# A change to a kernel

A Trainium2 kernel in raw Bass. Each change is traced through the code before it is run; then its result is given, and at the end why.

## The inputs

From the reference program:

~~~python
D_MODEL = 1024
BATCH = 1
SEQ = 512
DEPTH = 2
GRID_W = 64
CHUNK = 128
EPS = 1e-6
MIX_WIDTH = D_MODEL
RET_HEADS = 8
RET_DH = (MIX_WIDTH // 2) // RET_HEADS
RET_WIDTH = RET_HEADS * RET_DH
ROPE_BASE = 10000.0
NA_HEADS = 8
NA_DH = (MIX_WIDTH // 2) // NA_HEADS
NA_WIDTH = NA_HEADS * NA_DH
NA_WIN_R = 8
NA_WIN_C = 16
NA_QBLK = 16
AB_IN_DIM = 4 * RET_WIDTH + 3 * NA_WIDTH
SSD_INNER = 2 * D_MODEL
SSD_HEADDIM = 64
SSD_HEADS = SSD_INNER // SSD_HEADDIM
SSD_GROUPS = 4
SSD_HPG = SSD_HEADS // SSD_GROUPS
SSD_STATE = 128
SSD_CONV = 5
SSD_XBC = SSD_INNER + 2 * SSD_GROUPS * SSD_STATE
SSD_IN_DIM = SSD_INNER + SSD_XBC + 2 * SSD_HEADS
FFN_DIM = 2816
FFN_CONV = 3
N_EVEN = (DEPTH + 1) // 2
N_ODD = DEPTH // 2
CHUNK_2 = 64
N_MIXERS = 4
N_A = len(range(0, DEPTH, N_MIXERS))
N_B = len(range(1, DEPTH, N_MIXERS))
N_C = len(range(2, DEPTH, N_MIXERS))
N_D = len(range(3, DEPTH, N_MIXERS))
Q_BLOCK = 128
MLA_HEADS = 16
MLA_NOPE = 64
MLA_ROPE = 32
MLA_V = 64
def setup_inputs(seed=0):
    out = dict(first_inputs(seed))
    for name, value in second_inputs(seed + 1).items():
        if name != "x":
            out[name + "_2"] = value
    return out
def setup_inputs(seed=0):
    import zlib
    import numpy as np
    out = dict(_drawn_inputs(seed))
    spreads = {}
    factors = {'c_conv_b': 2.952,
     'norm_mix_2': 6.07,
     'norm_ffn_2': 3.682,
     'mla_q_norm_2': 8.0,
     'mla_kv_norm_2': 8.0,
     'mla_q_gain_2': 8.0,
     'mla_k_gain_2': 8.0,
     'mlstm_head_norm_2': 8.0}
    for name, (base, spread) in spreads.items():
        noise = np.random.default_rng([zlib.crc32(name.encode()), seed]).standard_normal(out[name].shape)
        drawn = base * np.exp(spread * noise) if base else spread * noise
        out[name] = __import__('jax').numpy.asarray(drawn.astype(out[name].dtype))
    for name, factor in factors.items():
        out[name] = (out[name] * factor).astype(out[name].dtype)
    return out
~~~

## The kernel

This version passes the check below. Parts that the changes do not touch are left out, as marked.

~~~python
import math
from contextlib import ExitStack
import numpy as np
import concourse.bass as bass
from concourse import mybir
F32 = mybir.dt.float32
F32R = mybir.dt.float32r
ALU = mybir.AluOpType
ACT = mybir.ActivationFunctionType
AX = mybir.AxisListType
P = 128
SEQ = 512
DM = 1024
KT = DM // P
NT = SEQ // P
EPS = 1e-6
HD = 64
BLOCK = 8 * P
RET_HEADS = 8
NA_HEADS = 8
GRID_W = 64
ROWS = SEQ // GRID_W
WIN_R, WIN_C, QBLK = 8, 16, 16
# ... lines 24 to 26 left out
MLA_HEADS, MLA_QK, MLA_NOPE, MLA_ROPE = 16, 96, 64, 32
Q_RANK, KV_RANK = 384, 256
ML_HEADS = 4
GATE_CAP = 15.0
# ... lines 31 to 36 stand in the diff
          ("up1", 44), ("down1", 22), ("mla_d", 6), ("mla_q", 6), ("mla_kv", 4),
          ("mla_o", 8), ("mlp_up0", 32), ("mlp_down0", 32), ("ml_in", 25), ("ml_out", 8),
          ("mlp_up1", 32), ("mlp_down1", 32)]
FIRST = {}
_at = 0
for _name, _n in STREAM:
    FIRST[_name] = _at
    _at += _n
NBLOCKS = _at
# ... lines 46 to 60 left out
RPB_READ = 48 * 15
# ... lines 62 to 101 left out
class At:
    def __init__(self, base, r=None, step=4):
        self.base, self.r, self.step = base, r, step
    def __add__(self, k):
        return At(self.base + k, self.r, self.step)
    def half(self):
        return At(self.base // 2, self.r, self.step // 2)
    def quarter(self):
        return At(self.base // 4, self.r, self.step // 4)
    def value(self, mult=1, plus=0):
        b = self.base * mult + plus
        return b if self.r is None else self.r * (self.step * mult) + b
def tiles(eng, lo, hi, group=4):
    trips = (hi - lo) // group
    if trips >= 2:
        with eng.Fori(0, trips) as r:
            for c in range(group):
                yield At(lo + c, r, group)
        lo += trips * group
    for m in range(lo, hi):
        yield At(m)
def build(nc, A, stop=None):
    with ExitStack() as ctx:
        sems = {}
        def sem(name):
            if name not in sems:
                sems[name] = ctx.enter_context(nc.semaphore(name))
            return sems[name]
# ... lines 130 to 132 left out
        def place(name, n, dt=F32, at=None):
            if at is None:
                at = top[0]
                top[0] += (n + 7) // 8 * 8
            assert at + n <= words, (name, at, n, words)
            return nc.alloc_sbuf_tensor_at(name, [P, n], dt, offset=base_byte + 4 * at), at
        xT, _ = place("xT", KT * SEQ)
        wraw, w_at = place("wraw", 4 * BLOCK)
        wlo, _ = place("wlo", 4 * BLOCK, F32R, at=w_at)
        whi, _ = place("whi", 4 * BLOCK, F32R)
        hnhi, hn_at = place("hnhi", KT * SEQ, F32R)
        hnlo, _ = place("hnlo", KT * SEQ, F32R)
        ahi, a_at = place("ahi", 2 * SEQ, F32R)
# ... lines 146 to 152 stand in the diff
        arena_n = words - top[0]
        arena, arena_at = place("arena", arena_n)
# ... lines 155 to 160 stand in the diff
            if isinstance(m, At):
                if m.r is None:
                    m = m.base
                else:
                    return arena[lo:hi, bass.ds(m.value(SEQ), SEQ)]
            return arena[lo:hi, m * SEQ:(m + 1) * SEQ]
        def col(name, i=0, lo=0, hi=P):
            if isinstance(i, At):
                if i.r is not None:
                    return cols[lo:hi, bass.ds(i.value(1, COL[name]), 1)]
                i = i.base
            return cols[lo:hi, COL[name] + i:COL[name] + i + 1]
        def xt(m):
            return xT[:, m * SEQ:(m + 1) * SEQ]
# ... lines 175 to 191 left out
        def const(v, lo=0, hi=P):
            i = CONSTS[v]
            return stats[lo:hi, i:i + 1]
        def ordered(name):
            steps = [0]
            def step(eng, instruction):
                steps[0] += 1
                instruction.then_inc(sem(name), 1)
# ... lines 200 to 205 stand in the diff
                         A["w"][bass.ds(i.value(), 1), :, :] if i.r is not None else A["w"][i.base:i.base + 1])\
                .then_inc(sem(f"w_loaded{slot}"), 16)
        def sp_stream(sp):
            sp_load(sp, At(2))
            sp_load(sp, At(3))
            rows = FIRST["c_in"] + 17
            for i in map(At, range(4, 32)):
                sp.wait_ge(sem("w_used"), i.value(1, -3))
# ... lines 214 to 220 stand in the diff
                    for h in range(5):
                        ssd_load(sp, h)
                for i in tiles(sp, lo, hi) if lo != Z0 + 5 else map(At, range(lo, hi)):
                    sp.wait_ge(sem("w_used"), i.value(1, -3))
# ... lines 225 to 230 stand in the diff
                sp.wait_ge(sem("rot_done"), n - 1)
            out, src = rot_swap(n), tile(ROTARY[n])
            for lo in range(0, P, 32):
                a = lo + 32 if lo // 32 % 2 == 0 else lo - 32
                sp.dma_start(out[lo:lo + 32, :], src[a:a + 32, :]).then_inc(sem(f"swapped{n % 2}"), 16)
# ... lines 236 to 241 left out
        def act_split(act, i):
            if i.base >= NBLOCKS:
                return
            slot = i.base % 4
            act.wait_ge(sem(f"w_loaded{slot}"), i.quarter().value(16, 16))
            act.activation(whi[:, slot * BLOCK:(slot + 1) * BLOCK], wraw[:, slot * BLOCK:(slot + 1) * BLOCK],
                           ACT.Copy).then_inc(sem("w_hi"), 1)
        def act_split_quarter(act, i, q):
            at = i % 4 * BLOCK + q * 2 * P
            act.wait_ge(sem(f"w_loaded{i % 4}"), i // 4 * 16 + 16)
            ins = act.activation(whi[:, at:at + 2 * P], wraw[:, at:at + 2 * P], ACT.Copy)
            if q == 3:
                ins.then_inc(sem("w_hi"), 1)
        def dve_split_quarter(dve, i, q):
            at = i % 4 * BLOCK + q * 2 * P
            dve.wait_ge(sem("w_hi"), i + 1)
            ins = dve.tensor_tensor(wlo[:, at:at + 2 * P], wraw[:, at:at + 2 * P], whi[:, at:at + 2 * P], ALU.subtract)
            if q == 3:
                ins.then_inc(sem("w_lo"), 1)
        def dve_split(dve, i):
# ... lines 262 to 268 stand in the diff
            at = i.base % 4 * BLOCK + part * (BLOCK // 2)
            dve.wait_ge(sem("w_hi"), i.base + 1)
            ins = dve.tensor_tensor(wlo[:, at:at + BLOCK // 2], wraw[:, at:at + BLOCK // 2], whi[:, at:at + BLOCK // 2],
                                    ALU.subtract)
            if part:
                ins.then_inc(sem("w_lo"), 1)
        def w_parts(i, c, n=P):
            at = (i.base % 4) * BLOCK + c
            return whi[:, at:at + n], wlo[:, at:at + n]
        def three(pe, out, w, a, start, stop):
            (wh, wl), (ah, al) = w, a
            pe.matmul(out, wh, ah, start=start, stop=False)
            pe.matmul(out, wh, al, start=False, stop=False)
            return pe.matmul(out, wl, ah, start=False, stop=stop)
        def hn_parts(k):
            return hnhi[:, k * SEQ:(k + 1) * SEQ], hnlo[:, k * SEQ:(k + 1) * SEQ]
# ... lines 285 to 287 left out
        NORM_G = [("mix_pre", 0), ("ffn_pre", 0), ("mix_pre", 8), ("ffn_pre", 8),
                  ("mix2", 0), ("ffn2", 0), ("mix2", 8), ("ffn2", 8)]
        POSTED = (1, 2, 3, 4)
        def act_rsqrt(act, src, dst, scale, eps, done, lo=0, hi=P):
# ... lines 292 to 306 left out
                    act.wait_ge(sem("x_ready"), 8 * (n - 1) + m + 1)
# ... lines 308 to 319 left out
        def act_square(act, m):
            act.activation(mt(m), xt(m), ACT.Square).then_inc(sem("norm_sq"), 1)
# ... lines 322 to 333 left out
                    ins.then_inc(sem("norm_added"), 1)
# ... lines 335 to 337 left out
            pe.wait_ge(sem("norm_added"), n + 1)
            pe.matmul(bank[4][:, :], ones, mt(0), start=True, stop=True).then_inc(sem("norm_sum"), 1)
        def act_norm_rstd(act, n):
            act.wait_ge(sem("norm_sum"), n + 1)
            act_rsqrt(act, bank[4][:, :], rstd[:, :], 1.0 / DM, EPS, "norm_rstd")
        def act_first_split(act, name, norm):
            if norm == 0:
                act_split(act, At(FIRST[name] + 2))
            if norm not in POSTED:
                for m in range(KT):
                    act_square(act, m)
            act_split(act, At(FIRST[name] + 3))
            act_norm_rstd(act, norm)
        def dve_first_split(dve, name, norm):
            if norm in POSTED:
                dve_norm_sum(dve, norm, 1, 3)
                dve_split(dve, At(FIRST[name] + 3))
                dve_norm_sum(dve, norm, 3, KT)
                return
            dve_split(dve, At(FIRST[name] + 2))
            dve_norm_sum(dve, norm, 1, KT)
            dve_split(dve, At(FIRST[name] + 3))
# ... lines 360 to 370 left out
        def act_next(act, name, m):
            n = AHEAD.get(name, next_block)(m)
            if n is not None:
                act_split(act, (n if m.r is not None else At(n)) + FIRST[name])
        def dve_next(dve, name, m):
            n = AHEAD.get(name, next_block)(m)
            if n is not None:
                dve_split(dve, (n if m.r is not None else At(n)) + FIRST[name])
        def dve_scaled(dve, name, m, norm, out, done, scale=None, view=None, hi=P):
            wait_up(dve, name, m)
            if m.base == 0:
                dve.wait_ge(sem("norm_rstd"), norm + 1)
# ... lines 383 to 390 left out
        def pe_up(pe, name, norm, segments, between=None):
            b0 = FIRST[name]
# ... lines 393 to 396 left out
                    between(pe, m)
# ... lines 398 to 404 stand in the diff
                        mm = three(pe, bank[m.base % 4][:, :], w_parts(i, k * P), hn_parts(k), k == 0, k == KT - 1)
                        if m.r is None and m.base == first and k == (1 if norm in POSTED else 3):
                            pe_norm_sum(pe, norm)
                    mm.then_inc(sem("w_used"), 1)
                    if between and m.r is None:
# ... lines 410 to 416 stand in the diff
                        continue
# ... lines 418 to 425 left out
                for b, lag in enumerate(lags):
# ... lines 427 to 431 left out
                    if lag:
                        if k == 0:
                            weights(b)
                            if norm in POSTED:
                                pe.wait_ge(sem("post_unit"), 10 * norm - 7 + b)
                        mm = three(pe, bank[b][:, :], w_parts(At(b0 + b), k * P), hn_parts(k), k == 0, k == KT - 1)
                    else:
                        mm = pe.matmul(bank[b][:, :], w_parts(At(b0 + b), k * P)[0], hn_parts(k)[1], start=False,
                                       stop=k == KT - 1)
# ... lines 441 to 452 stand in the diff
            dve.wait_ge(sem("a_hi"), k.value(1, A0[name] + 1))
            c = (k.base % 2) * SEQ
            dve.tensor_tensor(alo[:, c:c + SEQ], MIXERS[name][0](k), ahi[:, c:c + SEQ], ALU.subtract).then_inc(sem("a_lo"), 1)
        def split_at(name, K, k):
            return k.r is not None or {"c_out": 2, "ml_out": 1}.get(name, 0) <= k.base < K - 1
        def act_down(act, name, K, begun):
            b0 = FIRST[name]
# ... lines 460 to 477 left out
        def pe_down(pe, name, K, d, free):
            b0 = FIRST[name]
            order = BANKS_FREED.get(name, (4, 5, 6, 7, 0, 1, 2, 3))
# ... lines 481 to 484 left out
            last = K - 1 if d < 4 else K - 2
# ... lines 486 to 492 stand in the diff
                        mm = part(k, m)
                    mm.then_inc(sem("w_used"), 1)
            skew = K - 1 - last
            for s in range(KT + 2 * skew):
# ... lines 497 to 503 stand in the diff
                        mm.then_inc(sem("w_used"), 1)
                if s >= 2 * skew:
                    m = s - 2 * skew
                    part(At(K - 1), m).then_inc(sem("down_done" if m < KT - 1 else "w_used"), 1)
# ... lines 508 to 515 left out
                pe_row(pe, name, k, lo, hi)
# ... lines 517 to 523 stand in the diff
                mm = pe_product(pe, name, At(k), m)
            if hi == KT:
                mm.then_inc(sem("w_used"), 1)
        def pe_product(pe, name, k, m):
            c = (k.base % 2) * SEQ
            return three(pe, bank[m][:, :], w_parts(k + FIRST[name], m * P), (ahi[:, c:c + SEQ], alo[:, c:c + SEQ]),
                         k.r is None and k.base == 0, k.r is None and k.base == D_OF[name][1] - 1)
        def wait_down(eng, name, K, d, m):
# ... lines 532 to 538 stand in the diff
            return bank[c // HALF][:, c:c + HALF]
# ... lines 540 to 584 left out
                dve.tensor_tensor(x, x, y, ALU.add).then_inc(sem("x_ready" if i else "post_unit"), 1)
# ... lines 586 to 590 left out
            dve.tensor_tensor(xt(1), xt(1), mt(1), ALU.add).then_inc(sem("x_ready"), 1)
# ... lines 592 to 594 left out
                    dve.tensor_tensor(xt(2), xt(2), mt(2), ALU.add).then_inc(sem("x_ready"), 1)
# ... lines 596 to 600 left out
            pool.wait_ge(sem("x_ready"), 8 * d + 3)
            for m in range(3, KT):
                pool.wait_ge(sem("post_unit"), 10 * d + m + 3)
                pool.tensor_tensor(xt(m), xt(m), mt(m), ALU.add).then_inc(sem("x_ready"), 1)
# ... lines 605 to 608 left out
                    dve.tensor_tensor(xt(m), xt(m), bank[m][:, :], ALU.add).then_inc(sem("x_ready"), 1)
# ... lines 610 to 613 left out
        D_OF = {"ab_out": (0, 8), "down0": (1, 22), "c_out": (2, 16), "down1": (3, 22),
# ... lines 615 to 617 left out
        for name_, (_, k_) in D_OF.items():
# ... lines 619 to 643 left out
        def dve_ffn_up(dve, f):
            b0 = FIRST[f"up{f}"]
            for lo, hi in ((0, 4), (4, 40), (40, 44)):
                for m in tiles(dve, lo, hi):
# ... lines 648 to 663 left out
                    dve.scalar_tensor_tensor(out=c[:, 0:SEQ - 1], in0=u[:, 1:SEQ], scalar=col("fw", m + (132 * f + 88)),
                                             in1=c[:, 0:SEQ - 1], op0=ALU.mult, op1=ALU.add).then_inc(sem("ffn_conv"), 1)
                    if m.base % 2 == 1:
                        p = m.half()
                        dve.wait_ge(sem("ffn_conv"), m.value(1, 44 * f + 1))
                        dve.wait_ge(sem("ffn_gelu"), p.value(1, 22 * f + 1))
# ... lines 670 to 704 stand in the diff
                dve.scalar_tensor_tensor(out=u, in0=y, scalar=-1.0, in1=y, op0=ALU.mult, op1=ALU.min)\
                    .then_inc(sem("sp_neg"), 1)
            if 1 in stages:
                dve.wait_ge(sem("sp_exp"), k + 1)
                dve.tensor_scalar(w, u, 1.0, None, ALU.add).then_inc(sem("sp_w"), 1)
# ... lines 710 to 742 left out
        def pe_softmax(pe, n0, items, soft, turned, turn_banks, first, before, hook, begun, part=None):
# ... lines 744 to 797 left out
                                       scale=items[n]["scale"][e], accum_out=stat(1, n, e)).then_inc(sem("item_exp"), 1)
# ... lines 799 to 831 left out
        SHIFT = [0, 64, 128, 192, 256, 320, 384]
# ... lines 833 to 920 left out
        ROTARY = (0, 4, 1, 5, 2, 6, 3, 7)
# ... lines 922 to 957 left out
            def value(s):
                j, t = divmod(s, 4)
                pe.wait_ge(sem("ret_probs"), 2 * s + 2)
                if s == 0:
                    pe.wait_ge(sem("v_turned"), 4)
                if t == 0 and j >= 2:
                    pe.wait_ge(sem("ret_out"), j - 1)
                for e in range(2):
                    lo, hi = rows(e)
                    c = t * SEQ + (2 * j + e) * HD
                    mm = pe.matmul(bank[2 + j % 2][lo:hi, :], vs_ret[:, c:c + HD], ret_probs(s, e), start=t == 0, stop=t == 3)
                mm.then_inc(sem("ret_valued"), 1)
# ... lines 970 to 996 left out
                act.wait_ge(sem("w_used"), FIRST["ab_in"] + 28)
# ... lines 998 to 1066 left out
            def free(pe):
                if n == 0:
                    pe.wait_ge(sem("v_turned"), 11)
                    pe.wait_ge(sem("ret_probs"), 30)
                if b == 0 and j >= 2:
                    pe.wait_ge(sem("na_out"), j - 1)
# ... lines 1073 to 1098 left out
            pool.wait_ge(sem("w_used"), FIRST["ab_in"] + 28)
# ... lines 1100 to 1213 left out
        Z0 = FIRST["c_in"] + 25
# ... lines 1215 to 1291 left out
            dve.wait_ge(sem("w_used"), Z0 + j + 1)
# ... lines 1293 to 1433 left out
                    pe.wait_ge(sem("w_lo"), Z0 + j + 1)
# ... lines 1435 to 1439 left out
                    mm.then_inc(sem("w_used"), 1)
# ... lines 1441 to 1577 left out
        def krope(lo=0, hi=P):
# ... lines 1579 to 1592 left out
        RMS = [(0, 3, "qn", Q_RANK), (3, 5, "kvn", KV_RANK)]
# ... lines 1594 to 1645 left out
                dve.wait_ge(sem("w_used"), FIRST["mla_d"] + 6)
# ... lines 1647 to 1681 left out
        UNIT_BANK = [(0, 2, 3)[u % 3] for u in range(12)] + [2 if kind == "v" else (4, 7, 3)[j % 3] for kind, j in UNITS[12:]]
# ... lines 1683 to 1687 left out
                eng.wait_ge(sem("w_used"), PROJ[i][0] + 1)
# ... lines 1689 to 1703 left out
                pe.wait_ge(sem("w_lo"), b + 1)
# ... lines 1705 to 1714 left out
                mm.then_inc(sem("w_used" if LAST[i] else "proj_done"), 1)
# ... lines 1716 to 1891 left out
            def free(pe):
                if b == 0:
                    pe.wait_ge(sem("mv_turned"), j + 1 if j != 1 else 8)
                if n == 0:
                    pe.wait_ge(sem("head_normed"), 7)
                if b == 0 and j >= 2:
                    pe.wait_ge(sem("mla_out"), j - 1)
# ... lines 1899 to 1913 left out
        def nothing(eng, n=None):
            pass
        def pe_mla_soft(pe, part):
            def before(pe, n):
                if n == 0:
                    pe.wait_ge(sem("pair_read"), 8)
                    pe.wait_ge(sem("q_built"), 4)
                if n % 4 == 0:
                    pe.wait_ge(sem("head_normed"), n // 4 + 1)
# ... lines 1923 to 2123 left out
        def pe_ml(pe):
# ... lines 2125 to 2142 left out
                pe.matmul(ml_bank(h, 2)[:, :], ones, ml_column(h), start=True, stop=True).then_inc(sem("ml_bottom"), 1)
# ... lines 2144 to 2150 stand in the diff
                if hi == KT:
                    mm.then_inc(sem("w_used"), 1)
# ... lines 2153 to 2182 left out
                    act.wait_ge(sem("ml_out"), 2 * (h - 1))
# ... lines 2184 to 2242 left out
                dve.tensor_tensor(y, y, tile(16 + 2 * h + i), ALU.mult).then_inc(sem("ml_out"), 1)
# ... lines 2244 to 2300 left out
            eng.wait_ge(sem("ml_out"), k.value(1, 1))
# ... lines 2302 to 2314 left out
        def hidden(kind, base):
            def ready(eng, k):
                eng.wait_ge(sem(kind), k.value(1, base + 1))
            return ready
        def hidden_banks(kind, total):
            def free(pe, m):
# ... lines 2321 to 2333 stand in the diff
                      "c_out": ((0, 0, 7), (1, 0, 2), (1, 2, 6), (0, 7, 8), (1, 6, 7), (1, 7, 8)),
# ... lines 2335 to 2337 left out
        def act_out(act, name):
            d, K = D_OF[name]
# ... lines 2340 to 2370 left out
                sp.wait_ge(sem("x_ready"), 56 + m + 1)
# ... lines 2372 to 2374 left out
        def _(pool):
# ... lines 2376 to 2378 left out
            pool.wait_ge(sem("norm_sum"), 1)
# ... lines 2380 to 2384 left out
            pool.wait_ge(sem("x_ready"), 8)
# ... lines 2386 to 2391 left out
            pool.wait_ge(sem("x_ready"), 24)
# ... lines 2393 to 2402 stand in the diff
            act_exp_ln(act)
# ... lines 2404 to 2484 left out
    def up(w, order=None):
# ... lines 2486 to 2549 left out
    rows = [rpb.reshape(NA_HEADS, -1)[:, s:s + RPB_READ] for s in (15 * (15 - c) + 7 - r for c in range(QBLK) for r in range(ROWS))]
# ... lines 2551 to 2566 left out
~~~

## The check

Each version is built for the chip and then run in the instruction-level simulator with its race detector on. The run must end, and the outputs must be finite and agree with the reference within bounds. A version can fail by a data race, a semaphore race, a deadlock, NaN or inf, wrong values, a read of memory that it has not written, or a refusal by the build. The simulator fills memory that was never written with NaN and refuses most reads of bytes that still belong to an earlier tile.

## Change 1, to the kernel above

~~~diff
--- before.py
+++ after.py
@@ -31,6 +31,9 @@
 FGATE = 32
 NGATE = FGATE + ML_HEADS
 MLP_TILES = 4 * DM // P
+PLAIN = 8
+PAIRS = (MLP_TILES - PLAIN) // 2
+QUARTER = 4 * P
 WIDE = 897
 NEG = -1e30
 STREAM = [("ab_in", 28), ("ab_out", 8), ("up0", 44), ("down0", 22), ("c_in", 41), ("c_out", 16),
@@ -146,7 +149,7 @@
         alo, _ = place("alo", 2 * SEQ, F32R)
         mT, m_at = place("mT", KT * SEQ)
         rstd, _ = place("rstd", SEQ)
-        sq, _ = place("sq", 2 * SEQ)
+        sq, sq_at = place("sq", 2 * SEQ)
         cols, _ = place("cols", NCOLS)
         base_t, _ = place("base_t", TABLE_WORDS["base"])
         stats, _ = place("stats", 32)
@@ -155,6 +158,10 @@
         over_hn, _ = place("over_hn", 2 * KT * SEQ, at=hn_at)
         cq_parts, _ = place("cq_parts", 6 * SEQ, F32R, at=m_at)
         over_a, _ = place("over_a", 4 * SEQ, at=a_at)
+        quarter_lo, _ = place("quarter_lo", 7 * QUARTER, F32R, at=arena_at + MLP_TILES * SEQ + 4 * 2 * QUARTER)
+        odd_lo, _ = place("odd_lo", QUARTER, F32R, at=sq_at + QUARTER)
+        tok_hi, _ = place("tok_hi", 4 * 2 * QUARTER, F32R, at=arena_at + MLP_TILES * SEQ)
+        tok_lo, _ = place("tok_lo", 4 * 2 * QUARTER, F32R, at=m_at)
         ident, ones = base_t[:, 0:P], base_t[:, P:2 * P]
         bank = [ctx.enter_context(nc.psum_tensor(f"bank{i}", [P, SEQ], F32)) for i in range(8)]
         def tile(m, lo=0, hi=P):
@@ -200,6 +207,8 @@
                 eng.wait_ge(sem(name), steps[0])
             return step
         act_order, dve_order = ordered("act_order"), ordered("dve_order")
+        def extra(b):
+            return 5 * PAIRS * sum(b >= FIRST[f"mlp_down{f}"] for f in range(2))
         def sp_load(sp, i):
             slot = i.base % 4
             sp.dma_start(wraw[:, slot * BLOCK:(slot + 1) * BLOCK],
@@ -214,7 +223,7 @@
                 sp_load(sp, i)
                 if i.base >= 22 and i.base < 30:
                     sp_rotary(sp, i.base - 22)
-            for lo, hi in ((32, rows), (rows, Z0 + 5), (Z0 + 5, Z0 + 18), (Z0 + 18, NBLOCKS)):
+            for lo, hi in ((32, rows), (rows, Z0 + 5), (Z0 + 5, Z0 + 18), (Z0 + 18, FIRST["mlp_up0"] + PLAIN + 4)):
                 if lo == rows:
                     sp.wait_ge(sem("rows_stored"), 16)
                     sp.wait_ge(sem("dt_rows"), 3)
@@ -225,6 +234,12 @@
                     sp_load(sp, i)
                     if lo == Z0 + 5:
                         sp_rows(sp, i.base - lo)
+            for f in range(2):
+                sp_pairs(sp, f)
+                rest = FIRST[f"mlp_down{f}"] + 4
+                for i in tiles(sp, rest, NBLOCKS if f else FIRST["mlp_up1"] + PLAIN + 4):
+                    sp.wait_ge(sem("w_used"), i.value(1, extra(rest) - 3))
+                    sp_load(sp, i)
         def sp_rotary(sp, n):
             sp.wait_ge(sem("ab_read"), 8)
             if n >= 2:
@@ -262,7 +277,7 @@
             if i.base >= NBLOCKS:
                 return
             slot = i.base % 4
-            dve.wait_ge(sem("w_hi"), i.value(1, 1))
+            dve.wait_ge(sem("w_hi"), i.value(1, 1 + extra(i.base)))
             dve.tensor_tensor(wlo[:, slot * BLOCK:(slot + 1) * BLOCK], wraw[:, slot * BLOCK:(slot + 1) * BLOCK],
                               whi[:, slot * BLOCK:(slot + 1) * BLOCK], ALU.subtract).then_inc(sem("w_lo"), 1)
         def dve_split_half(dve, i, part):
@@ -398,7 +413,7 @@
             for lo, hi, read, more in segments:
                 for m in tiles(pe, max(lo, first), hi):
                     i = m + b0
-                    pe.wait_ge(sem("w_lo"), i.value(1, 1))
+                    pe.wait_ge(sem("w_lo"), i.value(1, 1 + extra(b0)))
                     if read:
                         pe.wait_ge(sem(read), m.value(1, more))
                     for k in range(KT):
@@ -410,7 +425,7 @@
                         between(pe, m.base)
         def pe_up_first(pe, b0, norm, lags):
             def weights(b):
-                pe.wait_ge(sem("w_lo"), b0 + b + 1)
+                pe.wait_ge(sem("w_lo"), b0 + b + 1 + extra(b0))
             for s in range(KT + max(lags[-1], 1)):
                 for b, lag in enumerate(lags):
                     if lag:
@@ -441,12 +456,12 @@
                     if k == KT - 1:
                         mm.then_inc(sem("w_used"), 1)
         def wait_up(eng, name, m):
-            eng.wait_ge(sem("w_used"), m.value(1, FIRST[name] + 1))
+            eng.wait_ge(sem("w_used"), m.value(1, FIRST[name] + 1 + extra(FIRST[name])))
         def act_high(act, name, k):
             src, ready, _ = MIXERS[name]
             ready(act, k)
             if k.base >= 2:
-                act.wait_ge(sem("w_used"), k.value(1, FIRST[name] - 1))
+                act.wait_ge(sem("w_used"), k.value(1, FIRST[name] - 1 + extra(FIRST[name])))
             c = (k.base % 2) * SEQ
             act.activation(ahi[:, c:c + SEQ], src(k), ACT.Copy).then_inc(sem("a_hi"), 1)
         def dve_low_part(dve, name, k):
@@ -486,7 +501,7 @@
             for lo, hi in ((2, last),) if name in FIRST_ROWS else ((0, 1), (1, last)):
                 for k in tiles(pe, lo, hi):
                     pe.wait_ge(sem("a_lo"), k.value(1, A0[name] + 1))
-                    pe.wait_ge(sem("w_lo"), k.value(1, b0 + 1))
+                    pe.wait_ge(sem("w_lo"), k.value(1, b0 + 1 + extra(b0)))
                     for m in order if lo == 0 else range(KT):
                         if lo == 0:
                             free(pe, m)
@@ -497,7 +512,7 @@
                 if s in (0, 2 * skew):
                     k = last + (s > 0)
                     pe.wait_ge(sem("a_lo"), A0[name] + k + 1)
-                    pe.wait_ge(sem("w_lo"), b0 + k + 1)
+                    pe.wait_ge(sem("w_lo"), b0 + k + 1 + extra(b0))
                 if skew and s < KT:
                     mm = part(At(K - 2), s)
                     if s == KT - 1:
@@ -517,7 +532,7 @@
         def pe_row(pe, name, k, lo, hi):
             if lo == 0:
                 pe.wait_ge(sem("a_lo"), A0[name] + k + 1)
-                pe.wait_ge(sem("w_lo"), FIRST[name] + k + 1)
+                pe.wait_ge(sem("w_lo"), FIRST[name] + k + 1 + extra(FIRST[name]))
             for m in BANKS_FREED[name][lo:hi]:
                 if k == 0:
                     MIXERS[name][2](pe, m)
@@ -532,7 +547,7 @@
             if m < KT - 1:
                 eng.wait_ge(sem("down_done"), 7 * d + m + 1)
             else:
-                eng.wait_ge(sem("w_used"), FIRST[name] + K)
+                eng.wait_ge(sem("w_used"), FIRST[name] + K + extra(FIRST[name]))
         HALF = SEQ // 2
         HALVES = (0, HALF)
         def post_squares(c):
@@ -670,35 +685,339 @@
                         dve.tensor_tensor(tile(p), cbuf(m + -1), c, ALU.mult).then_inc(sem("ffn_hidden"), 1)
         def pe_ffn_up(pe, f, norm):
             pe_up(pe, f"up{f}", norm, [(2, 4, None, 0), (4, 44, "ffn_u", 44 * f - 3)])
+        def pair_counts(order):
+            return {q: i + 1 for i, q in enumerate(order)}
+        def before(*steps):
+            return [(q, n) for q, n in steps if 0 <= n < PAIRS]
+        USED = pair_counts([s for c in range(PAIRS + 1) for s in before(
+            ("a11", c), ("s3", c - 1), ("s4", c - 1), ("s1", c), ("a22", c - 1), ("a12", c), ("s2", c))])
+        SPLIT = pair_counts(before(("a11", 0), ("s1", 0), ("a12", 0), ("s2", 0), ("a22", 0)) + [
+            s for c in range(PAIRS) for s in before(("a11", c + 1), ("s3", c), ("s4", c), ("s1", c + 1), ("a22", c + 1),
+                                                    ("a12", c + 1), ("s2", c + 1))])
+        def first_pair(f):
+            return FIRST[f"mlp_up{f}"] + PLAIN
+        def used(f, q, n):
+            return first_pair(f) + extra(first_pair(f)) + USED[q, n]
+        def split(f, q, n):
+            return first_pair(f) + extra(first_pair(f)) + SPLIT[q, n]
+        def plain_used(f, m):
+            return FIRST[f"mlp_up{f}"] + extra(first_pair(f)) + m + 1
+        def relu_done(f, m):
+            return 32 * f + m + 1
+        POOL_SUMS, COPIES, DVE_SUMS = 1 + 4 * PAIRS, 5 + 2 * PAIRS, 7 + 2 * PAIRS
+        TOKEN_SUMS = ("t3", "t1", "t2", "t4")
+        SUM_AT = {"s1": 0, "s2": 1, "s3": 2, "s4": 3}
+        def pool_summed(f, q, n):
+            return POOL_SUMS * f + 1 + 4 * n + SUM_AT[q] + 1
+        def z_copied(f, n):
+            return COPIES * f + 5 + 2 * n + 1
+        def w_copied(f, n):
+            return COPIES * f + 5 + 2 * n + 2
+        def w_summed(f, n):
+            return DVE_SUMS * f + 7 + 2 * n + 1
+        def c_summed(f, n):
+            return DVE_SUMS * f + 7 + 2 * n + 2
+        def token_low(f, t):
+            return DVE_SUMS * f + 3 + TOKEN_SUMS.index(t) + 1
+        TOKEN_AT = {"t4": 0, "t3": 1, "t1": 2, "t2": 3}
+        HALF_N = SEQ // 2
+        def token(t, k=None):
+            a = TOKEN_AT[t] * 2 * QUARTER
+            return slice(a, a + 2 * QUARTER) if k is None else slice(a + k * HALF_N, a + (k + 1) * HALF_N)
+        def sum_raw(q):
+            return over_a[:, SUM_AT[q] * SEQ:(SUM_AT[q] + 1) * SEQ]
+        def block_raw(f, n, q):
+            i = first_pair(f) + 2 * n + (q in ("a21", "a22"))
+            a = i % 4 * BLOCK + (q in ("a12", "a22")) * QUARTER
+            return wraw[:, a:a + QUARTER]
+        def wait_block(eng, f, n, second):
+            i = first_pair(f) + 2 * n + second
+            eng.wait_ge(sem(f"w_loaded{i % 4}"), i // 4 * 16 + 16)
+        def quarter_hi(f, q, n):
+            freed, half = {"a11": (4, 0), "s1": (4, 1), "a12": (5, 0), "s2": (5, 1), "s3": (6, 0), "s4": (6, 1),
+                           "a22": (7, n % 2)}[q]
+            a = (FIRST[f"mlp_up{f}"] + freed) % 4 * BLOCK + half * QUARTER
+            return whi[:, a:a + QUARTER]
+        def quarter_low(q, n):
+            if q == "a22" and n % 2:
+                return odd_lo[:, :]
+            a = ("a11", "s1", "a12", "s2", "s3", "s4", "a22").index(q) * QUARTER
+            return quarter_lo[:, a:a + QUARTER]
+        def pair_bank(n, c):
+            return bank[3 * (n % 2) + "xwz".index(c)][:, 0:HALF_N]
+        def pair_tile(n, second, half):
+            return tile(PLAIN + 2 * n + second)[:, half * HALF_N:(half + 1) * HALF_N]
+        def w_copy(n):
+            return sq[:, n % 2 * HALF_N:(n % 2 + 1) * HALF_N]
+        def sp_pairs(sp, f):
+            for i in range(first_pair(f) + 4, FIRST[f"mlp_down{f}"] + 4):
+                n = (i - first_pair(f)) // 2 - 2
+                sp.wait_ge(sem("w_lo"), split(f, "a12" if n else "a22", n))
+                sp.wait_ge(sem("sum_pool"), pool_summed(f, "s4", n))
+                sp_load(sp, At(i))
+        def pool_pairs(pool, f):
+            pool.wait_ge(sem("sum_copied"), COPIES * f + 1)
+            pool.wait_ge(sem("norm_added"), 6 + 2 * f)
+            b = over_a[:, :].rearrange("p (k s) -> p k s", k=4)
+            pool.tensor_tensor(mT[:, token("t1")].rearrange("p (k s) -> p k s", k=4), b[:, :, HALF_N:SEQ], b[:, :, 0:HALF_N],
+                               ALU.subtract).then_inc(sem("sum_pool"), 1)
+            pool.wait_ge(sem("sum_pool"), POOL_SUMS * f + 1)
+            pool.wait_ge(sem("sum_dve"), DVE_SUMS * f + 1)
+            for n in range(PAIRS):
+                wait_block(pool, f, n, 0)
+                wait_block(pool, f, n, 1)
+                if n:
+                    pool.wait_ge(sem("w_lo"), split(f, "s1", n - 1))
+                pool.tensor_tensor(sum_raw("s1"), block_raw(f, n, "a21"), block_raw(f, n, "a22"), ALU.add)\
+                    .then_inc(sem("sum_pool"), 1)
+                if n:
+                    pool.wait_ge(sem("w_lo"), split(f, "s2", n - 1))
+                pool.wait_ge(sem("sum_pool"), pool_summed(f, "s1", n))
+                pool.tensor_tensor(sum_raw("s2"), sum_raw("s1"), block_raw(f, n, "a11"), ALU.subtract)\
+                    .then_inc(sem("sum_pool"), 1)
+                if n:
+                    pool.wait_ge(sem("w_lo"), split(f, "s3", n - 1))
+                pool.tensor_tensor(sum_raw("s3"), block_raw(f, n, "a11"), block_raw(f, n, "a21"), ALU.subtract)\
+                    .then_inc(sem("sum_pool"), 1)
+                if n:
+                    pool.wait_ge(sem("w_lo"), split(f, "s4", n - 1))
+                pool.wait_ge(sem("sum_pool"), pool_summed(f, "s2", n))
+                pool.tensor_tensor(sum_raw("s4"), block_raw(f, n, "a12"), sum_raw("s2"), ALU.subtract)\
+                    .then_inc(sem("sum_pool"), 1)
         def act_mlp_up(act, f):
-            b0 = FIRST[f"mlp_up{f}"]
-            for lo, hi in ((0, 4), (4, MLP_TILES - 4), (MLP_TILES - 4, MLP_TILES)):
-                for m in tiles(act, lo, hi):
-                    if m.base == 0:
-                        act_first_split(act, f"mlp_up{f}", 5 + 2 * f)
+            name, norm = f"mlp_up{f}", 5 + 2 * f
+            g, g0 = NORM_G[norm]
+            def hidden_square(m):
+                act.wait_ge(sem("mlp_relu"), relu_done(f, m))
+                act.activation(tile(m), tile(m), ACT.Square).then_inc(sem("mlp_hidden"), 1)
+            def token_high(t):
+                if t == "t1":
+                    act.wait_ge(sem("sum_pool"), POOL_SUMS * f + 1)
+                else:
+                    act.wait_ge(sem("sum_dve"), DVE_SUMS * f + {"t3": 1, "t2": 2, "t4": 3}[t])
+                act.activation(tok_hi[:, token(t)], mT[:, token(t)], ACT.Copy).then_inc(sem("sum_copied"), 1)
+            def high(q, n):
+                if n == 0 or (q, n) == ("a22", 1):
+                    act.wait_ge(sem("w_used"), plain_used(f, {"a11": 4, "s1": 4, "a12": 5, "s2": 5, "s3": 6, "s4": 6, "a22": 7}[q]))
+                else:
+                    act.wait_ge(sem("w_used"), used(f, q, n - 2 if q == "a22" else n - 1))
+                if q in SUM_AT:
+                    act.wait_ge(sem("sum_pool"), pool_summed(f, q, n))
+                    src = sum_raw(q)
+                else:
+                    wait_block(act, f, n, q == "a22")
+                    src = block_raw(f, n, q)
+                act.activation(quarter_hi(f, q, n), src, ACT.Copy).then_inc(sem("w_hi"), 1)
+            def copy_z(n):
+                act.wait_ge(sem("w_used"), used(f, "a11", n))
+                if n == 0:
+                    act.wait_ge(sem("mlp_relu"), relu_done(f, 6))
+                if n >= 2:
+                    act.wait_ge(sem("mlp_relu"), relu_done(f, PLAIN + 2 * (n - 2) + 1))
+                act.activation(pair_bank(n, "z"), pair_bank(n, "x"), ACT.Copy).then_inc(sem("sum_copied"), 1)
+            def copy_w(n):
+                act.wait_ge(sem("w_used"), used(f, "s1", n))
+                if n >= 2:
+                    act.wait_ge(sem("sum_dve"), c_summed(f, n - 2))
+                act.activation(w_copy(n), pair_bank(n, "w"), ACT.Copy).then_inc(sem("sum_copied"), 1)
+            for m in range(PLAIN):
+                if m == 0:
+                    for j in range(KT):
+                        act_square(act, j)
+                    act_split(act, At(FIRST[name] + 3))
+                    for j in range(4):
+                        ins = act.activation(over_a[:, j * SEQ:(j + 1) * SEQ], xt(j), ACT.Copy, scale=col(g, g0 + j))
+                    ins.then_inc(sem("sum_copied"), 1)
+                    act_norm_rstd(act, norm)
+                elif m <= 5:
+                    act_next(act, name, At(m))
+                if m == 1:
+                    token_high("t3")
+                if m == 2:
+                    token_high("t1")
+                hidden_square(m)
+                if m == 4:
+                    token_high("t2")
+                    token_high("t4")
+                if m == 5:
+                    high("a11", 0)
+                if m == 6:
+                    high("s1", 0)
+                    high("a12", 0)
+                    high("s2", 0)
+            for n in range(PAIRS):
+                copy_z(n)
+                if n == 0:
+                    high("a22", 0)
+                if n + 1 < PAIRS:
+                    high("a11", n + 1)
+                high("s3", n)
+                high("s4", n)
+                copy_w(n)
+                if n + 1 < PAIRS:
+                    high("s1", n + 1)
+                if n:
+                    hidden_square(PLAIN + 2 * (n - 1))
+                if n + 1 < PAIRS:
+                    high("a22", n + 1)
+                    high("a12", n + 1)
+                if n:
+                    hidden_square(PLAIN + 2 * (n - 1) + 1)
+                if n + 1 < PAIRS:
+                    high("s2", n + 1)
+            act.wait_ge(sem("w_used"), used(f, "s1", PAIRS - 1))
+            act_split(act, At(FIRST[f"mlp_down{f}"]))
+            act.wait_ge(sem("w_lo"), split(f, "s4", PAIRS - 1))
+            act_high(act, f"mlp_down{f}", At(0))
+            act_high(act, f"mlp_down{f}", At(1))
+            act.wait_ge(sem("w_used"), used(f, "s2", PAIRS - 1))
+            act_split(act, At(FIRST[f"mlp_down{f}"] + 1))
+            hidden_square(MLP_TILES - 2)
+            hidden_square(MLP_TILES - 1)
+            act.wait_ge(sem("w_used"), used(f, "a22", PAIRS - 1))
+        def dve_mlp_up(dve, f):
+            name, norm = f"mlp_up{f}", 5 + 2 * f
+            g, g0 = NORM_G[norm]
+            def relu(out, src, half=None):
+                by = rstd[:, :] if half is None else rstd[:, half * HALF_N:(half + 1) * HALF_N]
+                return dve.scalar_tensor_tensor(out=out, in0=src, scalar=0.0, in1=by, op0=ALU.max, op1=ALU.mult)
+            def tokens(t):
+                half = slice(0, HALF_N) if t == "t4" else slice(HALF_N, SEQ)
+                if t == "t3":
+                    dve.wait_ge(sem("sum_copied"), COPIES * f + 1)
+                if t == "t2":
+                    dve.wait_ge(sem("sum_pool"), POOL_SUMS * f + 1)
+                if t == "t4":
+                    dve.wait_ge(sem("sum_dve"), DVE_SUMS * f + 2)
+                    dve.wait_ge(sem("norm_sum"), norm + 1)
+                for j in range(4):
+                    less = over_a[:, j * SEQ + HALF_N:(j + 1) * SEQ] if t == "t3" else mT[:, token("t1" if t == "t2" else "t2", j)]
+                    ins = dve.scalar_tensor_tensor(out=mT[:, token(t, j)], in0=xt(4 + j)[:, half], scalar=col(g, g0 + 4 + j),
+                                                   in1=less, op0=ALU.mult, op1=ALU.subtract)
+                ins.then_inc(sem("sum_dve"), 1)
+            def token_lows(t):
+                dve.wait_ge(sem("sum_copied"), COPIES * f + 1 + TOKEN_SUMS.index(t) + 1)
+                if t == "t1":
+                    dve.wait_ge(sem("sum_dve"), DVE_SUMS * f + 2)
+                if t == "t2":
+                    dve.wait_ge(sem("sum_dve"), DVE_SUMS * f + 3)
+                dve.tensor_tensor(tok_lo[:, token(t)], mT[:, token(t)], tok_hi[:, token(t)], ALU.subtract)\
+                    .then_inc(sem("sum_dve"), 1)
+            def low(q, n):
+                dve.wait_ge(sem("w_hi"), split(f, q, n))
+                src = sum_raw(q) if q in SUM_AT else block_raw(f, n, q)
+                dve.tensor_tensor(quarter_low(q, n), src, quarter_hi(f, q, n), ALU.subtract).then_inc(sem("w_lo"), 1)
+            def sum_w(n):
+                dve.wait_ge(sem("w_used"), used(f, "s2", n))
+                dve.wait_ge(sem("sum_copied"), w_copied(f, n))
+                dve.tensor_tensor(pair_bank(n, "w"), pair_bank(n, "z"), w_copy(n), ALU.add).then_inc(sem("sum_dve"), 1)
+            def sum_c(n):
+                dve.wait_ge(sem("w_used"), used(f, "s3", n))
+                dve.tensor_tensor(pair_tile(n, 1, 1), pair_bank(n, "z"), w_copy(n), ALU.add).then_inc(sem("sum_dve"), 1)
+            def relu_z(n):
+                dve.wait_ge(sem("sum_dve"), c_summed(f, n))
+                relu(pair_tile(n, 1, 1), pair_tile(n, 1, 1), 1)
+                dve.wait_ge(sem("w_used"), used(f, "s4", n))
+                relu(pair_tile(n, 0, 1), pair_bank(n, "w"), 1).then_inc(sem("mlp_relu"), 1)
+            for m in range(PLAIN):
+                if m == 0:
+                    dve_first_split(dve, name, norm)
+                    tokens("t3")
+                elif m <= 5:
+                    dve_next(dve, name, At(m))
+                wait_up(dve, name, At(m))
+                if m == 0:
+                    dve.wait_ge(sem("norm_rstd"), norm + 1)
+                relu(tile(m), bank[m % 4][:, :]).then_inc(sem("mlp_relu"), 1)
+                if m == 2:
+                    tokens("t2")
+                    tokens("t4")
+                if m == 3:
+                    token_lows("t3")
+                    token_lows("t1")
+                if m == 5:
+                    token_lows("t2")
+                    token_lows("t4")
+                if m == 6:
+                    low("a11", 0)
+                    low("s1", 0)
+            low("a12", 0)
+            low("s2", 0)
+            for n in range(PAIRS):
+                if n:
+                    sum_w(n - 1)
+                else:
+                    low("a22", 0)
+                if n + 1 < PAIRS:
+                    low("a11", n + 1)
+                if n:
+                    sum_c(n - 1)
+                low("s3", n)
+                if n:
+                    relu_z(n - 1)
+                low("s4", n)
+                if n + 1 < PAIRS:
+                    low("s1", n + 1)
+                if n:
+                    dve.wait_ge(sem("w_used"), used(f, "a22", n - 1))
+                    relu(pair_tile(n - 1, 1, 0), pair_bank(n - 1, "z"), 0).then_inc(sem("mlp_relu"), 1)
+                if n + 1 < PAIRS:
+                    low("a22", n + 1)
+                dve.wait_ge(sem("w_used"), used(f, "a12", n))
+                relu(pair_tile(n, 0, 0), pair_bank(n, "x"), 0)
+                if n + 1 < PAIRS:
+                    low("a12", n + 1)
+                    low("s2", n + 1)
+            dve_split(dve, At(FIRST[f"mlp_down{f}"]))
+            dve_low_part(dve, f"mlp_down{f}", At(0))
+            sum_w(PAIRS - 1)
+            dve_low_part(dve, f"mlp_down{f}", At(1))
+            sum_c(PAIRS - 1)
+            dve_split(dve, At(FIRST[f"mlp_down{f}"] + 1))
+            relu_z(PAIRS - 1)
+            dve.wait_ge(sem("w_used"), used(f, "a22", PAIRS - 1))
+            relu(pair_tile(PAIRS - 1, 1, 0), pair_bank(PAIRS - 1, "z"), 0).then_inc(sem("mlp_relu"), 1)
+        def pe_mlp_up(pe, f, norm):
+            pe_up(pe, f"mlp_up{f}", norm, [(2, 4, None, 0), (4, PLAIN, "mlp_relu", 32 * f - 3)])
+            def product(q, n, c, start=False):
+                pe.wait_ge(sem("w_lo"), split(f, q, n))
+                out, hi, lo = pair_bank(n, c), quarter_hi(f, q, n), quarter_low(q, n)
+                t = {"s1": "t1", "s2": "t2", "s3": "t3", "a22": "t4"}.get(q)
+                if t and n == 0:
+                    pe.wait_ge(sem("sum_dve"), token_low(f, t))
+                for j in range(4):
+                    if t:
+                        ah, al = tok_hi[:, token(t, j)], tok_lo[:, token(t, j)]
                     else:
-                        act_next(act, f"mlp_up{f}", m)
-                    if lo == MLP_TILES - 4 and m.base >= MLP_TILES - 2:
-                        act_high(act, f"mlp_down{f}", At(m.base - MLP_TILES + 2))
-                    act.wait_ge(sem("mlp_relu"), m.value(1, 32 * f + 1))
-                    act.activation(tile(m), tile(m), ACT.Square).then_inc(sem("mlp_hidden"), 1)
-        def dve_mlp_up(dve, f):
-            b0 = FIRST[f"mlp_up{f}"]
-            for lo, hi in ((0, 4), (4, MLP_TILES - 4), (MLP_TILES - 4, MLP_TILES)):
-                for m in tiles(dve, lo, hi):
-                    if m.base == 0:
-                        dve_first_split(dve, f"mlp_up{f}", 5 + 2 * f)
+                        half = slice(HALF_N, SEQ) if q == "s4" else slice(0, HALF_N)
+                        ah, al = (a[:, half] for a in hn_parts(j if q == "a11" else 4 + j))
+                    wh, wl = hi[:, j * P:(j + 1) * P], lo[:, j * P:(j + 1) * P]
+                    if start:
+                        mm = three(pe, out, (wh, wl), (ah, al), j == 0, j == 3)
                     else:
-                        dve_next(dve, f"mlp_up{f}", m)
-                    if lo == MLP_TILES - 4 and m.base >= MLP_TILES - 2:
-                        dve_low_part(dve, f"mlp_down{f}", At(m.base - MLP_TILES + 2))
-                    wait_up(dve, f"mlp_up{f}", m)
-                    if m.base == 0:
-                        dve.wait_ge(sem("norm_rstd"), 6 + 2 * f)
-                    dve.scalar_tensor_tensor(out=tile(m), in0=bank[m.base % 4][:, :], scalar=0.0, in1=rstd[:, :],
-                                             op0=ALU.max, op1=ALU.mult).then_inc(sem("mlp_relu"), 1)
-        def pe_mlp_up(pe, f, norm):
-            pe_up(pe, f"mlp_up{f}", norm, [(2, 4, None, 0), (4, 32, "mlp_relu", 32 * f - 3)])
+                        pe.matmul(out, wh, ah, start=False, stop=False, skip_group_check=True)
+                        pe.matmul(out, wh, al, start=False, stop=False, skip_group_check=True)
+                        mm = pe.matmul(out, wl, ah, start=False, stop=j == 3, skip_group_check=True)
+                mm.then_inc(sem("w_used"), 1)
+            for n in range(PAIRS + 1):
+                if n < PAIRS:
+                    pe.wait_ge(sem("mlp_relu"), relu_done(f, (4, 7)[n] if n < 2 else PLAIN + 2 * (n - 2)))
+                    product("a11", n, "x", True)
+                if n:
+                    pe.wait_ge(sem("sum_dve"), w_summed(f, n - 1))
+                    product("s3", n - 1, "z")
+                    product("s4", n - 1, "w")
+                if n < PAIRS:
+                    if n == 0:
+                        pe.wait_ge(sem("mlp_relu"), relu_done(f, 5))
+                    product("s1", n, "w", True)
+                if n:
+                    pe.wait_ge(sem("sum_dve"), c_summed(f, n - 1))
+                    product("a22", n - 1, "z")
+                if n < PAIRS:
+                    pe.wait_ge(sem("sum_copied"), z_copied(f, n))
+                    product("a12", n, "x")
+                    product("s2", n, "z")
         def dve_softplus(dve, k, y, t, stages=(0, 1, 2, 3)):
             u, w, c, r, l = t
             if 0 in stages:
@@ -2144,7 +2463,7 @@
             def gate_rows(j, lo, hi):
                 i = FIRST["ml_in"] + ML_O + j
                 if lo == 0:
-                    pe.wait_ge(sem("w_lo"), i + 1)
+                    pe.wait_ge(sem("w_lo"), i + 1 + extra(i))
                     pe.wait_ge(sem("ml_read"), ML_O + j)
                 for k in range(lo, hi):
                     mm = three(pe, bank[0][:, :], w_parts(At(i), k * P), hn_parts(k), k == 0, k == KT - 1)
@@ -2321,13 +2640,19 @@
                 if m < 4:
                     pe.wait_ge(sem(kind), total - 3 + m)
             return free
+        def pair_banks(total):
+            def free(pe, m):
+                if m < 6:
+                    pe.wait_ge(sem("mlp_relu"), total - {0: 2, 1: 2, 2: 2, 3: 1, 4: 1, 5: 0}[m])
+            return free
         MIXERS = {"ab_out": (ab_src, ab_ready, ab_free), "c_out": (ssd_src, ssd_ready, ssd_free),
                   "mla_o": (mla_src, mla_ready, mla_banks), "ml_out": (ml_src, ml_ready, ml_banks)}
         BANKS_FREED = {"ab_out": (4, 0, 1, 5, 2, 3, 6, 7), "mla_o": (0, 1, 4, 2, 3, 6, 7, 5),
-                       "c_out": (5, 3, 2, 1, 0, 6, 7, 4), "ml_out": (1, 2, 3, 4, 5, 6, 0, 7)}
+                       "c_out": (5, 3, 2, 1, 0, 6, 7, 4), "ml_out": (1, 2, 3, 4, 5, 6, 0, 7), "mlp_down0": (6, 7, 0, 1, 2, 3, 4, 5),
+                       "mlp_down1": (6, 7, 0, 1, 2, 3, 4, 5)}
         for f in range(2):
             MIXERS[f"down{f}"] = (tile, hidden("ffn_hidden", 22 * f), hidden_banks("ffn_u", 44 * (f + 1)))
-            MIXERS[f"mlp_down{f}"] = (tile, hidden("mlp_hidden", 32 * f), hidden_banks("mlp_relu", 32 * (f + 1)))
+            MIXERS[f"mlp_down{f}"] = (tile, hidden("mlp_hidden", 32 * f), pair_banks(32 * (f + 1)))
         POST = {0: ("mix_post", 0), 1: ("ffn_post", 0), 2: ("mix_post", 8), 3: ("ffn_post", 8)}
         FIRST_ROWS = {"ab_out": ((0, 4, 6), (1, 4, 6), (0, 6, 8), (1, 6, 8)),
                       "mla_o": ((0, 3, 5), (1, 3, 5), (0, 5, 8), (1, 5, 8)),
@@ -2393,10 +2718,12 @@
             pool.dma_start(arena[:, MLA_T["mmask"]:MLA_T["mmask"] + TABLE_WORDS["mla"]], A["t_mla"])\
                 .then_inc(sem("tables_loaded"), 16)
             pool_mla(pool)
-            pool.wait_ge(sem("x_ready"), 40)
+            pool_pairs(pool, 0)
+            pool.wait_ge(sem("w_used"), used(0, "a22", PAIRS - 1))
             pool.dma_start(arena[:, ML_T["stepF"]:ML_T["stepF"] + TABLE_WORDS["step"]], A["t_step"])\
                 .then_inc(sem("tables_loaded"), 16)
             pool_ml(pool)
+            pool_pairs(pool, 1)
         @block.scalar
         def _(act):
             act.dma_start(cols[:, 0:KT], A["cols"][:, 0:KT]).then_inc(sem("x_loaded0"), 16)
~~~

### Trace

1. Hunks in diff order.
- Constants: PLAIN = 8, PAIRS = (32-8)//2 = 12, QUARTER = 512.
- `sq_at` kept; new views `quarter_lo`, `odd_lo`, `tok_hi`, `tok_lo`.
- `extra(b)` adds 60 per `mlp_down` passed.
- SP stream: the plain loop stops at 261, then `sp_pairs` and the rest.
- `dve_split`, `pe_up`, `pe_up_first`, `wait_up`, `act_high`, `pe_down`, `pe_row`, `wait_down`, `gate_rows`: `extra` added to waits.
- The MLP up-projection is rewritten for ACT, DVE, PE and Pool, on banks 0-5 and semaphores sum_pool, sum_copied, sum_dve, w_hi, w_lo, w_used, mlp_relu, mlp_hidden.
- `pair_banks` and `BANKS_FREED` for `mlp_down`.
- Pool program: `pool_pairs` twice, and the step-table DMA waits differently.

2. Counts. From STREAM, mlp_up0 = 249, mlp_down0 = 281, ml_in = 313, mlp_up1 = 346, mlp_down1 = 378, NBLOCKS = 410. The first pair is block 257. Twelve pairs give 84 products in place of 24 blocks, a surplus of 60, equal to 5*PAIRS. First down block: `dve_split` waits 281+1+60 = 342 = 257+84+1. SP's first `rest` load, 285, waits w_used 285+60-3 = 342, which is block 281 used, in the same slot 1. For f = 1, extra(354) = 60 and extra(378) = 120. The counts agree.

3. Does each engine increment in table order? PE per trip: a11 n, s3 n-1, s4 n-1, s1 n, a22 n-1, a12 n, s2 n; USED lists the same. ACT: a11 0, s1 0, a12 0, s2 0, a22 0, then a11 1, s3 0, s4 0, s1 1, a22 1, a12 1, s2 1; DVE lows follow that order, and SPLIT equals it. sum_dve: t3, t2, t4, four lows (4-7), then w/c pairs from 8; `w_summed(0,0)` = 8. sum_copied: 1, four highs, then z = 6, w = 7. sum_pool: t1 = 1, s1 0 = 2. One engine increments each of these.

4. Is the algebra right? t1 = b12-b11, t3 = b22-b12, t2 = b22-t1, t4 = b21-t2; s1 = a21+a22, s2 = s1-a11, s3 = a11-a21, s4 = a12-s2. Bank x is a11*b11, then + a12*b21. Bank z starts as a copy of a11*b11, gains s2*t2, then s3*t3, then a22*t4, where the sign of t4 is already turned. Bank w is s1*t1, replaced by z + w_copy before s3 lands, then + s4*b22. The fourth quarter is z + w_copy after s3. All four are the Winograd forms. `hn_parts(4 + j)` with the second half only for s4 matches b22, and rstd is applied per token half.

5. Are z's accumulations valid when ACT seeds the bank? The Trainium skill's PSUM page says ACT writes leave the written bits alone, and a matmul without first_mm adds only where the bit is set. For n = 0, bank 2 was last written by plain tile 6 over all 512 columns, so the bits are set. For n = 1, bank 5 was last written as a 512-column output of mla_o or ml_out; the norm sum uses bank 4. Later z products never start a group there, so the bits stay set. Bank w gets bits from s1 with start over the same 256 columns.

6. PSUM collisions. a11 n writes x after relu_done(4), (7), or 8+2(n-2). s2 and a12 wait `z_copied`; s3 and s4 wait `w_summed`; a22 waits `c_summed`. `copy_z` at n = 2 waits relu_done(9), the last read of z 0. `sum_w` waits for used s2 and `w_copied`. s1 at n = 1 uses bank 4, whose norm read precedes relu through `norm_rstd`. Each operation has at most one PSUM input: `w_copy` is SBUF. Every handoff has its wait.

7. Raw weights. Load 261 goes over block 257 and waits w_lo at a22 0 plus sum_pool at s4 0. For n >= 1 a12 is the last direct quarter split. The last load, 284, has n = 11. Pool rewrites each sum only after `split(f, "s1", n - 1)` and its siblings. The readers of the raw bytes are covered.

8. whi and lows. a11/s1 take block 4's slot (253%4 = 1) after plain_used 4, and down block 281 has slot 1 too: ACT waits used s1 11, then used s2 11 for slot 2, and finally a22 11, the last product. `high(q, n)` waits used n-1, or n-2 for the doubled a22, and lows wait on that high, so quarter_lo and odd_lo are free. odd_lo is sq words 512-1023, w_copy words 0-511.

9. Aliases. over_a spans ahi and alo (1024+1024). Pool replaces its gain copies only after sum_pool 1 and sum_dve 1, so t1 and t3 have read them. ACT's `act_high` on down waits w_lo at s4 11, so every sum is consumed. tok_lo lies on mT: each low waits for the ACT copy, t1's also sum_dve 2, t2's sum_dve 3. t4 covers mt(0), which PE reads for the norm; `norm_sum` guards it, and Pool's t1 waits `norm_added`. Same-engine RAW: t4 after t2, s2 after s1, s4 after s2 and relu after sum_c each have a wait.

10. Can it hang? Middle trip, DVE iteration n: sum_w(n-1) needs s2 n-1 and copy_w(n-1), both from the previous trip; that frees s3 n-1 on PE, then sum_c, then relu_z after s4. ACT's copy_z(n) needs a11 n, whose low is from trip n-1 and whose bank is freed by relu_z(n-2). High s3 n needs s3 n-1, freed by sum_w. Pair n+1's blocks need pair n-1's a12 split (a22 for pair 0) and Pool's s4 n-1. Tail: DVE waits for ACT's split of block 281, which needs s1 11; split of 282 needs s2 11; relu_z(11) follows. Closed without a cycle. Plain start: high s1 0 needs blocks 257 and 258, freed by plain tiles 4 and 5.

11. Which blocks does `act_next` split at m <= 5? `next_block` is left out. The first split covers +3, and the new tail explicitly splits down blocks 0 and 1. Blocks 4..7 by m = 5, and 32, 33 at the old m = 30, 31 by an offset of two, would fit both ends.

12. Down banks. Banks 0-2 belong to pair 10 (mlp_relu 30 = total-2), 3 and 4 need 31, bank 5 needs 32. Order 6, 7, 0..5 fits.

13. Step table. The DMA waits used a22 11, the last reader of tok_hi and quarter_lo. Pool touches no PSUM. quarter_lo ends 24064 words into the arena; the total cannot be formed, since NCOLS and the tables are left out.

14. Waits without `extra`: `dve_split_half` and `dve_split_quarter` use i+1. Their callers are left out; called after block 281, the wait would pass early. The printed lines show no such call.

15. Weighing. No printed line yields a fault. The riskiest new access is the accumulation onto ACT-written z, closed by the bits of plain tile 6 and of the earlier full-width output in bank 5, plus `z_copied`. Remaining risk is arena space and unseen unshifted waits. The forecast is a pass.

Verdict before the run: it passes the check (chance of passing: 77 in 100).

### Result

The version passed the check.

## Why change 1 passed

A near version failed with a data race:

~~~text
RaceCondition: Single-core race (core 0)
WRITE(wraw_50) without proper synchronization with prior op READ(wraw_50) which is Activation instruction #1359, but this WRITE is only synchronized with Activation instructions through #1355. The current op is SDMA packets on HWDGE queue of SP (qSPDynamicHW) engines 0,1,2,3,4,5,6,7,8,9,10,11,12,13,14,15 (#331 on engine 0).
Prior Instruction I-4078 : ACT Activation wait:S[w_loaded2]>=1040 out=[dt.float32r@whi_52_set:[[4096, 128], [1, 512]]] in=[dt.float32@wraw_50_set+2560:[[4096, 128], [1, 512]], 0, 1, 0] func=ActivationFunctionType.Copy  update:S[w_hi]++1
[cut]
~~~

From that version to this one:

~~~diff
--- before.py
+++ after.py
@@ -753,5 +753,5 @@
             for i in range(first_pair(f) + 4, FIRST[f"mlp_down{f}"] + 4):
                 n = (i - first_pair(f)) // 2 - 2
-                sp.wait_ge(sem("w_lo"), split(f, "a12", n))
+                sp.wait_ge(sem("w_lo"), split(f, "a12" if n else "a22", n))
                 sp.wait_ge(sem("sum_pool"), pool_summed(f, "s4", n))
                 sp_load(sp, At(i))
~~~

The likeliest break is SP reloading a slot of `wraw` while ACT still splits a quarter of it. Rule, from the code: a reload needs a wait that covers the last read of the old block. `SPLIT` starts a11 0, s1 0, a12 0, s2 0, a22 0, so for n = 0 a22 comes fifth and a12 third; for n ≥ 1 a22 n comes before a12 n. Hence `split(f, "a12" if n else "a22", n)`: for f = 0 and n = 0 the wait is w_lo ≥ 262 instead of 260. DVE's `low` first waits on `w_hi`, so ACT's read is covered too, and `pool_summed(f, "s4", n)` covers Pool's reads.

The near version waited for a12 at every n. Its message fits `high("a22", 0)` exactly: w_loaded2 ≥ 1040 is block 258 (64·16+16), offset 2560 is slot 2, second half (2048+512). The unordered write is likely load 262, the next into slot 2. Counting ACT back from #1359 gives `copy_z`, `hidden_square(7)`, s2 and then a12 at #1355, where the message says the order ends. The simulator's pass says nothing about the chip (not run).

The trace in hindsight. The forecast was right. Step 7 decided it: it finds load 261 waiting at a22 0 and a12 last only for n ≥ 1; step 3's order supplies the reason. One detail of step 13 is false: a22 11 has odd n and reads `odd_lo`, so the last reader of `quarter_lo` is s4 11; the wait on used a22 11 still covers it, since USED puts s4 11 before a22 11. Step 11 rests on the left-out `next_block`, step 14 on left-out callers, step 13 on an arena total that cannot be formed, and step 5's last writer of bank 5 partly on left-out lines. The pass settles, for the simulator, that the arena fits, that no wait passes early enough to race, and that the values accumulated onto ACT-written z agree with the reference.

To carry over. When one wait guards the reload of a buffer read in several pieces, list the order of the piece reads for the first trip separately from the steady trips, and check that the awaited count covers the last read in each.
